# A change to a kernel

A Trainium2 kernel in Tile. Each change is traced through the code before it is run; then its result is given, and at the end why.

## The inputs

From the reference program:

~~~python
D_MODEL = 1024
BATCH = 1
SEQ = 1024
DEPTH = 1
DEC_BATCH = 8
DEC_SEQ = 8
PAST_LEN = 8192
PAGE_SIZE = 128
BRANCH_W = D_MODEL // 2
N_BRANCH = 4
HG_HEADS = 4
HG_DK = BRANCH_W // HG_HEADS
HG_DV = BRANCH_W // HG_HEADS
HG_CHUNK = 32
RW_HEAD = 64
RW_HEADS = BRANCH_W // RW_HEAD
RW_W_RANK = 64
RW_A_RANK = 64
RW_G_RANK = 128
RW_DECAY_SCALE = 0.606531
RW_GN_EPS = 64e-5
CF_WIDTH = 31
LRU_BLOCKS = 8
LRU_BW = BRANCH_W // LRU_BLOCKS
LRU_CONV = 4
LRU_C = 8.0
MLP_HIDDEN = 4 * D_MODEL
EPS = 1e-6
HG_COLS = 4 * BRANCH_W
RW_COLS = 3 * BRANCH_W + RW_W_RANK + RW_A_RANK + RW_G_RANK
CF_COLS = 2 * BRANCH_W
LRU_COLS = 2 * BRANCH_W
IN_COLS = HG_COLS + RW_COLS + CF_COLS + LRU_COLS
kernel_name = "hgrn2_rwkv7_conformer_rglru_parallel_decoder_step"
~~~

The reference program's inputs, by name, type and shape:

~~~text
x_prompt: float32 [1, 1024, 1024]
x_sample: float32 [8, 8, 1024]
state_hgrn: float32 [1, 8, 4, 128, 128]
state_rwkv: float32 [1, 8, 8, 64, 64]
state_rwkv_shift: float32 [1, 8, 1792]
state_conv: float32 [1, 8, 30, 512]
state_lru_h: float32 [1, 8, 512]
state_lru_conv: float32 [1, 8, 3, 512]
c_prompt: float32 [1, 1024]
c_sample: float32 [8, 1024]
ada_w: float32 [1, 1024, 6144]
ada_b: float32 [1, 6144]
norm_mix_g: float32 [1, 1024]
norm_mlp_g: float32 [1, 1024]
norm_final_g: float32 [1024]
w_in: float32 [1, 1024, 5888]
hg_lower: float32 [1, 512]
hg_norm_g: float32 [1, 512]
rw_mu: float32 [1, 1792]
rw_w0: float32 [1, 512]
rw_w_up: float32 [1, 64, 512]
rw_a0: float32 [1, 512]
rw_a_up: float32 [1, 64, 512]
rw_g_up: float32 [1, 128, 512]
rw_k_k: float32 [1, 512]
rw_k_a: float32 [1, 512]
rw_r_k: float32 [1, 512]
rw_ln_g: float32 [1, 512]
rw_ln_b: float32 [1, 512]
cf_dw: float32 [1, 31, 512]
cf_dw_b: float32 [1, 512]
cf_ln_g: float32 [1, 512]
cf_ln_b: float32 [1, 512]
lru_conv_w: float32 [1, 4, 512]
lru_conv_b: float32 [1, 512]
lru_wa: float32 [1, 8, 64, 64]
lru_ba: float32 [1, 512]
lru_wx: float32 [1, 8, 64, 64]
lru_bx: float32 [1, 512]
lru_lambda: float32 [1, 512]
w_branch: float32 [1, 4, 512, 1024]
w_gate: float32 [1, 1024, 4096]
b_gate: float32 [1, 4096]
w_out: float32 [1, 1024, 1024]
w_mlp1: float32 [1, 1024, 4096]
w_mlp2: float32 [1, 4096, 1024]
~~~

## The kernel

This version passes the check below. Parts that the changes do not touch are left out, as marked.

~~~python
from contextlib import ExitStack, nullcontext
import numpy as np
import concourse.bass as bass
import concourse.tile as tile
from concourse import mybir
from concourse._compat import with_exitstack
F32 = mybir.dt.float32
F32R = mybir.dt.float32r
I32 = mybir.dt.int32
U8 = mybir.dt.uint8
AF = mybir.ActivationFunctionType
OP = mybir.AluOpType
PSUM = bass.MemoryType.PSUM
DRAM = bass.MemoryType.DRAM
T = 1024
NS = 8
TS = 8
NT = T + NS * TS
# ... lines 19 to 24 stand in the diff
LN_EPS = 1e-5
_PV = [("hg_lower", 4), ("hg_norm_g", 4), ("rw_mu", 14), ("rw_w0", 4), ("rw_a0", 4), ("rw_k_k", 4), ("rw_k_a", 4),
       ("rw_r_k", 4), ("rw_ln_g", 4), ("rw_ln_b", 4), ("cf_dw", 124), ("cf_dw_b", 4), ("cf_ln_g", 4), ("cf_ln_b", 4),
       ("lru_conv_w", 16), ("lru_conv_b", 4), ("lru_ba", 4), ("lru_bx", 4), ("lru_lambda", 4), ("norm_mix_g", 8),
       ("norm_mlp_g", 8), ("norm_final_g", 8), ("b_gate", 32), ("ada_b", 48)]
PV = {}
_o = 0
for _n, _k in _PV:
    PV[_n] = _o
    _o += _k
NPV = _o
_CV = [("ident", 128), ("blk", 128), ("maskp", 128), ("masks", 128), ("bm", 8), ("sel", 16)]
# ... lines 37 to 43 left out
def _consts():
    c = np.zeros((128, NCV), np.float32)
    p = np.arange(128)
    def put(name, a):
        c[:, CV[name][0]:CV[name][0] + a.shape[1]] = a
# ... lines 49 to 58 left out
    for n, h in enumerate(HLV):
# ... lines 60 to 66 left out
def s3(a):
    return a.rearrange("p (s t) -> p s t", t=8)
class Net:
    def __init__(self, ctx, tc, A):
        self.ctx, self.tc, self.nc, self.A = ctx, tc, tc.nc, A
        self.slots = list(range(13))
    def act(self, out, in_, func=AF.Copy, bias=0.0, scale=1.0):
        return self.nc.scalar.activation(out, in_, func, bias=bias, scale=scale)
    def tt(self, out, a, b, op):
        return self.nc.vector.tensor_tensor(out, a, b, op=op)
    def stt(self, out, a, s, b, op0, op1):
        return self.nc.vector.scalar_tensor_tensor(out, a, s, b, op0=op0, op1=op1)
    def mm(self, out, lhsT, rhs, start=True, stop=True):
        return self.nc.tensor.matmul(out, lhsT, rhs, start=start, stop=stop, skip_group_check=True)
    def p(self, name, j=0):
        o = PV[name] + j
        return self.pv[:, o:o + 1]
    def c(self, name, rows=slice(0, 128)):
        a, b = CV[name]
        return self.cv[rows, a:b]
    def flat(self, name, slot):
        return self.fp.tile([128, 1120], F32, name=name, tag=f"f{self.slots[slot]}", bufs=1)
    def flat_b(self, name):
        return self.gp.tile([128, 1120], F32, name=name, tag="g")
    def base_pools(self):
# ... lines 92 to 101 stand in the diff
        nc.scalar.dma_start(self.cv, self.A["cv"])
        nc.scalar.dma_start(self.pv, self.A["pv"])
        self.ones = self.kp.tile([128, 128], F32, name="ones")
        nc.vector.memset(self.ones, 1.0)
        self.epst = self.kp.tile([128, 4], F32, name="epst")
        for i, e in enumerate((EPS, GN_EPS, LN_EPS)):
            nc.vector.memset(self.epst[:, i:i + 1], e)
        self.eps, self.gneps, self.lneps = (self.epst[:, i:i + 1] for i in range(3))
    def pmt(self, name="m"):
        return self.pm.tile([128, 512], F32, name=name, tag="m")
    def pgt(self, name="g"):
        return self.pg.tile([128, 512], F32, name=name, tag="pg")
    def weights(self, ap, prio=True):
        with self.tc.high_priority(offset=PRIO) if prio else nullcontext():
# ... lines 116 to 121 stand in the diff
    def products(self, ps, n0, n, W, X, k0, kt, nk=4):
        hi, lo = W
        xh, xl = X
        for k in range(k0, k0 + nk):
            i = k % 4
            a, b = xh(k)[:, n0:n0 + n], xl(k)[:, n0:n0 + n]
            self.mm(ps[:, :n], hi[:, i, :], a, start=k == 0, stop=False)
            self.mm(ps[:, :n], lo[:, i, :], a, start=False, stop=False)
            self.mm(ps[:, :n], hi[:, i, :], b, start=False, stop=k == kt - 1)
    def gemm(self, ap, kt, X, evac, chunks=CHUNKS):
        pss = [None] * len(chunks)
        for k0 in range(0, kt, 4):
            W = self.weights(ap[:, k0:k0 + 4, :])
            for i, (n0, n) in enumerate(chunks):
                if k0 == 0:
                    pss[i] = self.pgt("pg")
                self.products(pss[i], n0, n, W, X, k0, kt)
# ... lines 139 to 153 stand in the diff
            for (n0, n), pp in zip(CHUNKS, pss):
                for ps, W, (_, evac) in zip(pp, Ws, items):
                    self.products(ps, n0, n, W[k // 4], X, k, 8, 2)
                    if k == 6:
                        with self.tc.high_priority(offset=PRIO):
                            evac(ps, n0, n)
    def proj(self, mt, evac):
        self.gemm(self.A["w_in"][mt], KB8, self.H, evac)
    def split(self, hi, lo, src):
        self.act(hi, src)
        self.tt(lo, src, hi.bitcast(F32), OP.subtract)
    def log_table(self, after=()):
# ... lines 166 to 169 left out
    def lnp(self, out, ps, scale, eps):
        self.act(out, ps, AF.Ln, bias=eps, scale=scale)
    def exph(self, out):
        return self.act(out, out, AF.Exp, scale=-0.5)
# ... lines 174 to 176 left out
    def ada_init(self):
        nc = self.nc
        self.cs = self.kp.tile([128, KB8, 32], F32, name="cs")
        nc.scalar.dma_start(self.cs, self.A["cT"])
        self.act(self.cs, self.cs, AF.Silu)
        self.mod = self.kp.tile([128, 48, 9], F32, name="mod")
    def ada_chunk(self, n, pool, pieces):
        self.ada_sums(n, self.ada_parts(n, pool, pieces))
    def ada_parts(self, n, pool, pieces, sums=None, psum=None):
        nc = self.nc
        ps = (psum or self.pgt)("ada")
        w = KB8 // pieces
        for q in range(pieces):
            st = pool()
            nc.sync.dma_start(st, self.A["ada"][n][:, w * q:w * q + w, :])
            for i in range(w):
                k = w * q + i
                g = k % 4
                self.mm(ps[32 * g:32 * g + 32, :], self.cs[:, k, :], st[:, i, :], start=k < 4, stop=k >= 4)
        part = (sums or pool)()[:, 0, :]
        self.act(part, ps)
        return part
    def ada_sums(self, n, part, psum=None):
        p2 = (psum or self.pgt)("ada2")
        for m in range(4):
            self.mm(p2[:, m * 16:m * 16 + 16], part[:, m * 128:m * 128 + 128], self.c("sel"), start=m == 0)
        p2 = p2[:, :64].rearrange("p (a b) -> p a b", b=16)
        for m, o, w in ((0, 2 * n, 2), (2, 8 + 2 * n, 2)) if n < 4 else ((0, 4 * n, 4),):
            b = PV["ada_b"] + o
            self.tt(self.mod[:, o:o + w, :], p2[:, m:m + w, 0:9],
                    self.pv[:, b:b + w].unsqueeze(2).to_broadcast([128, w, 9]), OP.add)
    def scale_from(self, g, sc, k0=0, n=8):
        m = self.mod[:, sc * 8 + k0:sc * 8 + k0 + n, :]
        g = PV[g] + k0
        self.stt(m, m, 1.0, self.pv[:, g:g + n].unsqueeze(2).to_broadcast([128, n, 9]), OP.add, OP.mult)
    def modp(self, i, kb):
        return self.mod[:, i * 8 + kb, 0:1]
    def mods(self, i, kb):
        return self.mod[:, i * 8 + kb, 1:9].unsqueeze(2).to_broadcast([128, 8, 8])
    def sumsq(self, acc, x, tmp):
        if tmp is None:
            self.act(acc, x, AF.Square)
        else:
            self.act(tmp, x, AF.Square)
            self.tt(acc, acc, tmp, OP.add)
    def rms_finish(self, acc, out, chunks=CHUNKS):
        for n0, n in chunks:
            ps = self.pmt("rms")
            self.mm(ps[:, :n], self.ones, acc[:, n0:n0 + n])
            self.lnp(out[:, n0:n0 + n], ps[:, :n], 1.0 / D, self.eps)
            self.exph(out[:, n0:n0 + n])
    def split_mod(self, t, u, sc, sh, kb, hi, lo):
        q = s3(u)
        self.tt(q, s3(t), self.mods(sc, kb), OP.mult)
        self.tt(q, q, self.mods(sh, kb), OP.add)
        self.split(hi, lo, u)
    def rw_init(self):
        nc = self.nc
        kp = self.kp1
        self.shin = kp.tile([128, 14, 8], F32, name="shin")
        nc.scalar.dma_start(self.shin, self.A["st_shift"])
        self.shout = kp.tile([128, 14, 9], F32, name="shout")
        self.rdv = kp.tile([128, 22], F32, name="rdv")
        o, a = PV["rw_mu"], PV["rw_k_a"]
        nc.vector.tensor_scalar(self.rdv[:, 0:14], self.pv[:, o:o + 14], -1.0, 1.0, op0=OP.mult, op1=OP.add)
        nc.vector.tensor_scalar(self.rdv[:, 14:18], self.pv[:, a:a + 4], -1.0, 1.0, op0=OP.mult, op1=OP.add)
        self.rst64 = kp.tile([128, NT], U8, name="rst64")
        self.rst128 = kp.tile([128, NT], U8, name="rst128")
# ... lines 245 to 253 left out
    def rw_shift(self, *jobs, Ws=None):
        items = []
        for mt, out in jobs:
            i = mt - 16
            edge = self.rp.tile([128, 2], F32, name="edge", bufs=4)
            def evac(ps, n0, n, i=i, out=out, edge=edge):
                e = min(n, T - n0)
                mu, c = self.p("rw_mu", i), CHUNKS.index((n0, n))
                self.act(out[:, n0:n0 + n], ps[:, :n], AF.Identity, scale=self.rdv[:, i:i + 1])
                self.act(edge[:, c:c + 1] if e == n else self.shout[:, i, 0:1], ps[:, e - 1:e])
                o = out[:, n0 + 1:n0 + e]
                self.stt(o, ps[:, :e - 1], mu, o, OP.mult, OP.add)
                if c:
                    o = out[:, n0:n0 + 1]
                    self.stt(o, edge[:, c - 1:c], mu, o, OP.mult, OP.add)
                if e < n:
                    x, o = s3(ps[:, e:n]), s3(out[:, T:NT])
                    self.act(self.shout[:, i, 1:9], x[:, :, 7])
                    self.stt(o[:, :, 1:8], x[:, :, 0:7], mu, o[:, :, 1:8], OP.mult, OP.add)
                    self.stt(o[:, :, 0], self.shin[:, i, :], mu, o[:, :, 0], OP.mult, OP.add)
# ... lines 274 to 281 left out
        self.rw_shift((28, wd), (29, gd), Ws=Ws)
# ... lines 283 to 286 left out
    def small_mm(self, lhsT, rhs, evac, pool=None):
        for n0, n in CHUNKS:
# ... lines 289 to 291 left out
    def rw_block(self, j):
# ... lines 293 to 298 left out
        def pair(name, slot):
            return [self.flat(name + "0", slot)[:, :1024].rearrange("p (c a t) -> p c a t", a=2, t=64),
                    self.flat(name + "1", slot + 1)[:, :1024].rearrange("p (c a t) -> p c a t", a=2, t=64),
                    self.rp.tile([128, 1, 2, 64], F32, name=name + "s")]
        def parts(x):
            return x[:, 0:512], x[:, 512:1024], x[:, 1024:NT]
# ... lines 305 to 354 left out
        Gt.append(self.rp.tile([128, 1, 2, 128], F32, name="Gs"))
# ... lines 356 to 359 left out
        for c in range(0, 17, 4):
            w = min(4, 17 - c)
            pss = [self.pmt("G") for _ in range(2)]
# ... lines 363 to 371 left out
            g, u0, u1 = c // 4, 2 * c, 2 * c + 2 * w
# ... lines 373 to 426 left out
        py = None
        Hs = (slice(0, 64), slice(64, 128))
        Zc = lambda c, h: Gc(c)[64:128, h, 0:64]
        for c in [16] + list(range(16)):
            G = Gc(c)
# ... lines 432 to 461 left out
            else:
                pu, px = self.pmt("pus"), self.pmt("px")
# ... lines 464 to 487 left out
            if c % 8 == 0:
                py = self.py.tile([128, 512], F32, name="pyr", tag="py")
# ... lines 490 to 541 left out
    def hg_block(self, h):
# ... lines 543 to 561 left out
        acc = self.hp.tile([128, 9, 32], F32, name="hacc")
# ... lines 563 to 580 left out
        ev, od = slice(0, NT, 2), slice(1, NT, 2)
# ... lines 582 to 584 left out
        for hs in (64, 32, 16, 8, 4, 2):
# ... lines 586 to 588 left out
            X = self.flat("X", {64: 3, 32: 12, 16: 7, 8: 3, 4: 12, 2: 7}[hs])
            lo, hi = slice(0, hs), slice(hs, 2 * hs)
# ... lines 591 to 602 left out
            elif hs == 32:
# ... lines 604 to 608 left out
                for g in range(2):
                    R = slice(64 * g, 64 * g + 32)
# ... lines 611 to 613 left out
        for g in range(4):
            R = slice(32 * g, 32 * g + 32)
# ... lines 616 to 628 left out
        for sl, L in ((slice(0, 1024), 128), (slice(1024, NT), 8)):
# ... lines 630 to 637 left out
        for c0 in (0, 4, 8):
# ... lines 639 to 659 left out
            if c0 < 8:
                pss = self.pmt("hs")
# ... lines 662 to 694 left out
        sqt = self.flat("hsq", 3)
# ... lines 696 to 698 left out
        last = self.exph(rs_[:, :NT])
# ... lines 700 to 704 left out
    def cf_block(self, j):
# ... lines 706 to 710 left out
        st = self.cp.tile([128, 8, 30], F32, name="cst")
# ... lines 712 to 724 left out
        acc = self.flat_b("cacc")
        accs = acc[:, T:NT].rearrange("p (s t) -> p s t", t=8)
# ... lines 727 to 733 left out
    def cf_norm(self):
        nc = self.nc
        X = []
# ... lines 737 to 741 left out
        for n0, n in CHUNKS:
# ... lines 743 to 748 left out
            for j in range(4):
                s = self.lp.tile([128, 364], F32, name="gst", bufs=2)[:, :n]
                self.act(s, X[j][:, n0:n0 + n], AF.Square)
                self.mm(ps[:, :n], self.ones, s, start=j == 0, stop=j == 3)
            if n0 == 0:
                self.log_table()
            self.lnp(rs_[:, n0:n0 + n], ps[:, :n], 1.0 / 512, self.lneps)
        self.exph(rs_[:, :NT])
        for j in range(4):
            x = X[j][:, :NT]
            self.tt(x, x, rs_[:, :NT], OP.mult)
            self.act(x, x, AF.Silu, scale=self.p("cf_ln_g", j), bias=self.p("cf_ln_b", j))
            nc.gpsimd.dma_start(self.ysc[2][j], x)
    def lru_init(self):
        nc = self.nc
        kp = self.kp1
        self.lh = kp.tile([128, 4, 8], F32, name="lh")
        nc.scalar.dma_start(self.lh, self.A["st_lruh"])
        self.lc = kp.tile([128, 4, 8, 3], F32, name="lc")
        nc.scalar.dma_start(self.lc, self.A["st_lruc"])
        self.lho = kp.tile([128, 4, 9], F32, name="lho")
        self.lco = kp.tile([128, 4, 9, 3], F32, name="lco")
        self.lsp = kp.tile([128, 24], F32, name="lsp")
# ... lines 772 to 776 left out
        self.act(e, e, AF.Exp, scale=-1.0)
        ts(z, e, 2.0, None, op0=OP.add)
# ... lines 779 to 782 left out
        for n in range(23, 0, -2):
            self.tt(s, s, z2, OP.mult)
            ts(s, s, 1.0 / n, None, op0=OP.add)
        self.tt(s, s, z, OP.mult)
        self.stt(s, s, 2.0, m, OP.mult, OP.add)
# ... lines 788 to 791 left out
    def lru_block(self, j):
        nc = self.nc
        rp = self.flat_b("lrp")
        rs = rp[:, 3 + T:3 + T + 88].rearrange("p (s t) -> p s t", t=11)
        nc.gpsimd.memset(rp[:, 0:3], 0.0)
        nc.gpsimd.tensor_copy(rs[:, :, 0:3], self.lc[:, j])
        def ev_x(ps, n0, n):
            e = min(n, T - n0)
            self.act(rp[:, 3 + n0:3 + n0 + e], ps[:, :e])
# ... lines 801 to 808 left out
        nc.gpsimd.tensor_copy(self.lco[:, j, 0, :], rp[:, T:T + 3])
# ... lines 810 to 813 left out
        self.act(xc[:, 0:T], rp[:, 0:T], AF.Identity, scale=w(0), bias=self.p("lru_conv_b", j))
        self.act(xcs, rs[:, :, 0:8], AF.Identity, scale=w(0), bias=self.p("lru_conv_b", j))
        for i in range(1, 4):
            self.stt(xc[:, 0:T], rp[:, i:i + T], w(i), xc[:, 0:T], OP.mult, OP.add)
            self.stt(xcs, rs[:, :, i:i + 8], w(i), xcs, OP.mult, OP.add)
        rg, ig = self.flat_b("lrg"), self.flat_b("lig")
        self.small_mm(lw[:, 1, :], xc, lambda ps, n0, n: self.act(
            ig[:, n0:n0 + n], ps[:, :n], AF.Sigmoid, bias=self.p("lru_bx", j)), self.pgt)
        self.small_mm(lw[:, 0, :], xc, lambda ps, n0, n: self.act(
            rg[:, n0:n0 + n], ps[:, :n], AF.Sigmoid, bias=self.p("lru_ba", j)), self.pgt)
        self.tt(ig[:, :NT], ig[:, :NT], xc[:, :NT], OP.mult)
        th = xc
        self.act(th[:, :NT], rg[:, :NT], AF.Tanh, scale=self.sp_8[:, j:j + 1])
        e2 = self.flat_b("le2")
        self.act(e2[:, :NT], rg[:, :NT], AF.Exp, scale=self.sp_n16[:, j:j + 1])
        at = rg
        self.act(at[:, :NT], rg[:, :NT], AF.Exp, scale=self.sp_n8[:, j:j + 1])
        self.stt(e2[:, :NT], e2[:, :NT], 1.0, th[:, :NT], OP.add, OP.mult)
# ... lines 832 to 834 left out
        b0 = e2[:, T:NT].rearrange("p (s t) -> p s t", t=8)[:, :, 0]
        t8 = self.lp.tile([128, 8], F32, name="t8")
        self.tt(t8, a0, self.lh[:, j], OP.mult)
        self.tt(b0, b0, t8, OP.add)
        nc.vector.memset(a0, 0.0)
        hs = ig
        nc.vector.tensor_tensor_scan(hs[:, :NT], at[:, :NT], e2[:, :NT], 0.0, op0=OP.mult, op1=OP.add)
        nc.gpsimd.tensor_copy(self.lho[:, j, 0:1], hs[:, T - 1:T])
        nc.gpsimd.tensor_copy(self.lho[:, j, 1:9], hs[:, T:NT].rearrange("p (s t) -> p s t", t=8)[:, :, 7])
        self.tt(hs[:, :NT], hs[:, :NT], gl[:, :NT], OP.mult)
        nc.gpsimd.dma_start(self.ysc[3][j], hs[:, :NT])
# ... lines 846 to 851 stand in the diff
def trunk_kernel(ctx: ExitStack, tc: tile.TileContext, A):
    nc = tc.nc
    net = Net(ctx, tc, A)
    net.base_pools()
    net.ysc = [[net.dp.tile([128, NT], F32, name=f"y{b}_{j}") for j in range(4)] for b in range(4)]
    net.csc = [net.dp.tile([128, NT], F32, name=f"c{j}") for j in range(4)]
    with tc.high_priority(offset=3 * PRIO):
        net.ada_init()
    hctx = ExitStack()
    hpool = hctx.enter_context(tc.tile_pool(name="hpool", bufs=1, reuse_waits="tile"))
    Hh = [hpool.tile([128, NT], F32R, name=f"Hh{k}") for k in range(KB8)]
    Hl = [hpool.tile([128, NT], F32R, name=f"Hl{k}") for k in range(KB8)]
    net.H = (lambda k: Hh[k], lambda k: Hl[k])
    with tc.tile_pool(name="p0", bufs=1) as p0:
        adap = lambda: p0.tile([128, 1, 512], F32, name="adaw", tag="adaw", bufs=16)
        sums = lambda: p0.tile([128, 1, 512], F32, name="adas", tag="adas", bufs=2)
        def modulate(i, k):
            n0, n = CHUNKS[i]
            e = min(n, T - n0)
            x = X[k][:, n0:n0 + n]
            t = p0.tile([128, 364], F32, name="t", tag="t", bufs=8)[:, :n]
            hi, lo = Hh[k][:, n0:n0 + n], Hl[k][:, n0:n0 + n]
            if k % 2:
                net.act(hi[:, :e], x[:, :e], AF.Identity, scale=net.modp(1, k), bias=net.modp(0, k))
                nc.gpsimd.tensor_scalar(t[:, :e], x[:, :e], net.modp(1, k), net.modp(0, k), op0=OP.mult, op1=OP.add)
                net.tt(lo[:, :e], t[:, :e], hi[:, :e].bitcast(F32), OP.subtract)
            else:
                net.stt(t[:, :e], x[:, :e], net.modp(1, k), acc[:, n0:n0 + e], OP.mult, OP.mult)
                net.act(hi[:, :e], t[:, :e], AF.Identity, bias=net.modp(0, k))
                net.stt(lo[:, :e], t[:, :e], net.modp(0, k), hi[:, :e].bitcast(F32), OP.add, OP.subtract)
                if e < n:
                    net.tt(x[:, e:n], x[:, e:n], acc[:, T:NT], OP.mult)
            if e < n:
                net.split_mod(x[:, e:n], t[:, e:n], 1, 0, k, hi[:, e:n], lo[:, e:n])
        pyt = lambda name: net.py.tile([128, 512], F32, name=name, tag="py")
        pct = lambda name: net.pc.tile([128, 512], F32, name=name, tag="pc")
        with tc.high_priority(offset=2 * PRIO):
            X = [p0.tile([128, NT], F32, name=f"x{k}") for k in range(KB8)]
            for k in range(KB8):
                (nc.sync if k % 2 else nc.scalar).dma_start(X[k], A["xT"][k])
            acc = p0.tile([128, NT], F32, name="acc")
            net.log_table()
            for k in range(KB8):
                sq = p0.tile([128, NT], F32, name="sq", tag="sq", bufs=2)
                for n0, n in CHUNKS if k == 7 else ((0, NT),):
                    sl = slice(n0, n0 + n)
                    net.sumsq(acc[:, sl], X[k][:, sl], sq[:, sl] if k else None)
            net.rms_finish(acc, acc)
            for n0, n in CHUNKS:
                for k in range(1, KB8, 2):
                    nc.gpsimd.tensor_tensor(X[k][:, n0:n0 + n], X[k][:, n0:n0 + n], acc[:, n0:n0 + n], op=OP.mult)
            part = net.ada_parts(0, adap, 8, sums, pyt)
            Ws = [[net.weights(A["w_in"][mt][:, k0:k0 + 4, :], False) for k0 in (0, 4)] for mt in (28, 29)]
            for q in range(4):
                nxt = net.ada_parts(q + 1, adap, 8, sums, pyt) if q < 3 else None
                net.ada_sums(q, part, pct)
                net.scale_from("norm_mix_g", 1, 2 * q, 2)
                part = nxt
# ... lines 910 to 913 left out
    with ExitStack() as m:
        pool = lambda name, bufs=1: m.enter_context(tc.tile_pool(name=name, bufs=bufs, reuse_waits="tile"))
        net.kp1, net.hp, net.fp = pool("kp1"), pool("hp"), pool("fp")
        net.rp, net.cp, net.lp, net.gp = pool("rp"), pool("cp"), pool("lp"), pool("gp", NG)
# ... lines 918 to 920 left out
        net.rw_small(Ws)
        def gate_spill(b, mt):
            d = net.dp.tile([128, NT], F32, name=f"g{b}_{mt}")
            gsc[b, mt] = d
            def ev(ps, n0, n):
                t = net.lp.tile([128, 364], F32, name="gst", bufs=2)
                net.act(t[:, :n], ps[:, :n])
                nc.gpsimd.dma_start(d[:, n0:n0 + n], t[:, :n])
            net.gemm(A["w_gate"][b * 8 + mt], KB8, net.H, ev)
        spills = [(b, mt) for b in ORDER for mt in range(8)]
        adaw = lambda: net.flat_b("adaw")[:, :1024].rearrange("p (k m) -> p k m", m=512)
        fill = iter(spills)
        def filler(n):
            for _ in range(n):
                b, mt = next(fill)
                gate_spill(b, mt)
        ada = iter(range(4, 12))
        gens = {k: [f(j) for j in range(4)] for k, f in
                (("r", net.rw_block), ("h", net.hg_block), ("c", net.cf_block), ("l", net.lru_block))}
        steps = {**{k: lambda j, k=k: next(gens[k][j], None) for k in gens}, "n": lambda j: net.cf_norm(), "g": lambda j: filler(1), "a": lambda j: net.ada_chunk(next(ada), adaw, 4)}
        for j, order in enumerate(ROUNDS):
            for st in order:
                steps[st](j)
            net.slots = [net.slots[i] for i in (0, 5, 9, 2, 10, 7, 6, 4, 3, 1, 8, 11, 12)]
        assert not any(True for g in gens.values() for f in g for _ in f) and len(gsc) == len(spills) and next(ada, None) is None
# ... lines 946 to 949 left out
    hctx.close()
    mctx = ExitStack()
    merged = None
    with ExitStack() as m:
        mp = mctx.enter_context(tc.tile_pool(name="mp", bufs=1, reuse_waits="tile"))
        bp = m.enter_context(tc.tile_pool(name="bp", bufs=1, reuse_waits="tile"))
        ap, sp = (m.enter_context(tc.tile_pool(name=n, bufs=1, side="right", reuse_waits="tile")) for n in ("ap2", "sp2"))
        Mf = [mp.tile([128, NT], F32, name=f"M{k}") for k in range(KB8)]
        gates = []
        for bi, b in enumerate(ORDER):
            yh, yl = [], []
            for j in range(4):
                st = sp.tile([128, NT], F32, name="yst", tag="yst", bufs=2)
                nc.sync.dma_start(st, net.ysc[b][j])
                hi = (bp if bi % 2 else ap).tile([128, NT], F32R, name="yh", tag="yh", bufs=4)
                lo = (bp if bi % 2 else ap).tile([128, NT], F32R, name="yl", tag="yl", bufs=4)
                net.split(hi, lo, st)
                yh.append(hi)
                yl.append(lo)
            Y = (lambda k, yh=yh: yh[k], lambda k, yl=yl: yl[k])
            for mt in range(8):
                gt = mp.tile([128, NT], F32, name="gt", tag="gt", bufs=3)
                nc.sync.dma_start(gt, gsc[b, mt])
                gates.append(net.act(gt, gt, AF.Sigmoid, bias=net.p("b_gate", b * 8 + mt)))
                def ev(ps, n0, n):
                    sl = slice(n0, n0 + n)
                    if bi == 0:
                        net.tt(Mf[mt][:, sl], ps[:, :n], gt[:, sl], OP.mult)
                    else:
                        net.tt(gt[:, sl], ps[:, :n], gt[:, sl], OP.mult)
# ... lines 980 to 1076 stand in the diff
                        r, s = R[k][:, n0:n0 + n], rstd[:, n0:n0 + n]
                        if n0 + n < NT or k % 3 == 2:
                            net.act(r, r, AF.Copy, scale=net.p("norm_final_g", k))
                            nc.gpsimd.tensor_tensor(r, r, s, op=OP.mult)
# ... lines 1081 to 1086 stand in the diff
    a = {}
    x = np.concatenate([n["x_prompt"][0], n["x_sample"].reshape(64, D)], 0)
    a["xT"] = f(x.T.reshape(KB8, 128, NT))
    c = np.concatenate([n["c_prompt"], n["c_sample"]], 0)
    cp = np.zeros((128, KB8, 32), c.dtype)
    cp[:, :, :9] = c.T.reshape(KB8, 128, 9).transpose(1, 0, 2)
    a["cT"] = cp
    w = n["ada_w"][0]
    w = np.concatenate([w[:, :2048].reshape(D, 2, 4, 256).transpose(0, 2, 1, 3).reshape(D, 2048), w[:, 2048:]], 1)
    a["ada"] = f(w.reshape(KB8, 128, 12, 512).transpose(2, 1, 0, 3))
    def wt(w):
        K, M = w.shape
        return w.reshape(K // 128, 128, M // 128, 128).transpose(2, 1, 0, 3)
# ... lines 1100 to 1102 left out
    a["w_out"] = f(wt(n["w_out"][0]))
    a["w1"] = f(wt(n["w_mlp1"][0]))
    a["w2"] = f(np.stack([wt(n["w_mlp2"][0, g * 512:(g + 1) * 512]) for g in range(8)], 0))
    pv = np.zeros((128, NPV), np.float32)
    def put(name, v):
        v = v.reshape(-1, 128).T
        pv[:, PV[name]:PV[name] + v.shape[1]] = v
    for name, _ in _PV:
# ... lines 1111 to 1121 left out
    for t, name in enumerate(("lru_wa", "lru_wx")):
# ... lines 1123 to 1133 left out
_OUTS = {"y": (KB8, 128, NT), "o_hg": (4, 128, 9, 128), "o_rw": (4, 128, 9, 64), "o_shift": (128, 14, 9),
         "o_conv": (4, 128, 9, 30), "o_lruh": (128, 4, 9), "o_lruc": (128, 4, 9, 3)}
def _unpack(r):
    f = np.ascontiguousarray
    y = r["y"].reshape(D, NT).T
# ... lines 1139 to 1144 left out
    st = (hg, rw, sh, cv, lh, lc)
    return (f(y[None, :T]), f(y[T:].reshape(NS, TS, D))) + tuple(f(s[None, :1]) for s in st) + \
        tuple(f(s[None, 1:]) for s in st)
def kernel(**inputs):
# ... lines 1149 to 1153 left out
    A = {k: nc.dram_tensor(k, v.shape, mybir.dt.from_np(v.dtype), kind="ExternalInput").ap() for k, v in arrays.items()}
    for k, s in _OUTS.items():
        A[k] = nc.dram_tensor(k, s, F32, kind="ExternalOutput").ap()
# ... lines 1157 to 1160 left out
~~~

## The check

Each version is built for the chip and then run in the instruction-level simulator with its race detector on. The run must end, and the outputs must be finite and agree with the reference within bounds. A version can fail by a data race, a semaphore race, a deadlock, NaN or inf, wrong values, a read of memory that it has not written, or a refusal by the build. The simulator fills memory that was never written with NaN and refuses most reads of bytes that still belong to an earlier tile. Tile gives a tile its slot at its first write; tiles of one tag take their slots in the order in which the code first writes them, while other ready work may be reordered; a deadlock over slots is found when the kernel is built.

## Change 1, to the kernel above

~~~diff
--- before.py
+++ after.py
@@ -19,6 +19,10 @@
 D = 1024
 KB8 = D // 128
 CHUNKS = ((0, 364), (364, 362), (726, 362))
+HALF = NT // 2
+QU = HALF // 2
+HALVES = ((0, QU), (QU, QU)), ((HALF, QU), (HALF + QU, QU))
+QUARTERS = HALVES[0] + HALVES[1]
 DECAY = 0.606531
 EPS = 1e-6
 GN_EPS = 64e-5
@@ -92,10 +96,9 @@
         tc, nc, ctx = self.tc, self.nc, self.ctx
         self.kp = ctx.enter_context(tc.tile_pool(name="const", bufs=1))
         self.wp = ctx.enter_context(tc.tile_pool(name="wts", bufs=2))
-        self.pg = ctx.enter_context(tc.tile_pool(name="pg", bufs=3, space=PSUM))
-        self.pm = ctx.enter_context(tc.tile_pool(name="pm", bufs=3, space=PSUM))
-        self.pc = ctx.enter_context(tc.tile_pool(name="pc", bufs=1, space=PSUM))
-        self.py = ctx.enter_context(tc.tile_pool(name="py", bufs=1, space=PSUM))
+        self.stage = ExitStack()
+        psum = lambda name, bufs: self.stage.enter_context(tc.tile_pool(name=name, bufs=bufs, space=PSUM, reuse_waits="tile"))
+        self.py, self.pc, self.pm, self.pg = psum("py", 1), psum("pc", 1), psum("pm", 3), psum("pg", 3)
         self.dp = ctx.enter_context(tc.tile_pool(name="scr", bufs=1, space=DRAM))
         self.pv = self.kp.tile([128, NPV], F32, name="pv")
         self.cv = self.kp.tile([128, NCV], F32, name="cv")
@@ -116,6 +119,8 @@
             st = self.wp.tile([128, 4, 128], F32, name="wst", tag="wst", bufs=WST)
             hi = self.wp.tile([128, 4, 128], F32R, name="whi", tag="whi", bufs=WHI)
             lo = self.wp.tile([128, 4, 128], F32R, name="wlo", tag="wlo", bufs=WHI)
+            n = ap.shape[1]
+            st, hi, lo = st[:, :n, :], hi[:, :n, :], lo[:, :n, :]
             self.nc.sync.dma_start(st, ap)
             self.split(hi, lo, st)
         return hi, lo
@@ -139,15 +144,95 @@
                 if k0 + 4 == kt:
                     with self.tc.high_priority(offset=PRIO):
                         evac(pss[i], n0, n)
-    def gemm_cols(self, items, X):
-        Ws = [[self.weights(ap[:, k0:k0 + 4, :]) for k0 in (0, 4)] for ap, _ in items]
-        for n0, n in CHUNKS:
-            for W, (_, evac) in zip(Ws, items):
-                ps = self.pgt("pg")
-                for h in range(2):
-                    self.products(ps, n0, n, W[h], X, 4 * h, 8)
-                with self.tc.high_priority(offset=PRIO):
-                    evac(ps, n0, n)
+    def gemm_parts(self, parts, X, evac, chunks=CHUNKS):
+        pss = [None] * len(chunks)
+        xh, xl = X
+        for j, (ap, ks) in enumerate(parts):
+            hi, lo = self.weights(ap)
+            for i, (n0, n) in enumerate(chunks):
+                if j == 0:
+                    pss[i] = self.pgt("pg")
+                ps = pss[i]
+                for m, k in enumerate(ks):
+                    a, b = xh(k)[:, n0:n0 + n], xl(k)[:, n0:n0 + n]
+                    last = j == len(parts) - 1 and m == len(ks) - 1
+                    self.mm(ps[:, :n], hi[:, m, :], a, start=j == 0 and m == 0, stop=False)
+                    self.mm(ps[:, :n], lo[:, m, :], a, start=False, stop=False)
+                    self.mm(ps[:, :n], hi[:, m, :], b, start=False, stop=last)
+                if j == len(parts) - 1:
+                    with self.tc.high_priority(offset=PRIO):
+                        evac(ps, n0, n)
+    def seven_weights(self, aps):
+        with self.tc.high_priority(offset=PRIO):
+            n = iter(range(7))
+            def form(src):
+                pool = self.wp if next(n) < 4 else self.xw
+                bufs = 4 if pool is self.wp else 3
+                hi = pool.tile([128, 4, 128], F32R, name="whi", tag="whi", bufs=bufs)
+                lo = pool.tile([128, 4, 128], F32R, name="wlo", tag="wlo", bufs=bufs)
+                self.split(hi, lo, src)
+                return hi, lo
+            def block(ap, half):
+                st = self.wp.tile([128, 4, 128], F32, name="wst", tag="wst", bufs=WST)
+                self.nc.sync.dma_start(st, ap[:, 4 * half:4 * half + 4, :])
+                return st
+            def combined(a, b, op, out=None):
+                st = self.xw.tile([128, 4, 128], F32, name="wcm", tag="wcm", bufs=2) if out is None else out
+                self.tt(st, a, b, op)
+                return st
+            a11 = block(aps[0], 0)
+            W = {1: form(a11)}
+            a12 = block(aps[0], 1)
+            W[2] = form(a12)
+            a21 = block(aps[1], 0)
+            s3 = combined(a11, a21, OP.subtract)
+            a22 = block(aps[1], 1)
+            s1 = combined(a21, a22, OP.add, a21)
+            W[5] = form(s1)
+            s2 = combined(s1, a11, OP.subtract, a11)
+            W[6] = form(s2)
+            W[7] = form(s3)
+            W[4] = form(a22)
+            W[3] = form(combined(a12, s2, OP.subtract, a12))
+        return W
+    def product(self, ps, W, X, cs, start=True):
+        hi, lo = W
+        xh, xl = X
+        for c in cs:
+            for i in range(4):
+                self.mm(ps[:, c, :QU], hi[:, i, :], xh[c][i], start=start and i == 0, stop=False)
+                self.mm(ps[:, c, :QU], lo[:, i, :], xh[c][i], start=False, stop=False)
+                self.mm(ps[:, c, :QU], hi[:, i, :], xl[c][i], start=False, stop=i == 3)
+    def pqt(self, name):
+        return self.pq.tile([128, 2, 512], F32, name=name, tag="pq")
+    def seven(self, W, F, evac, cs):
+        pick = lambda t: t[:, cs[0]:cs[-1] + 1, :QU]
+        prio = lambda: self.tc.high_priority(offset=PRIO)
+        pa, pb = self.pqt("pa"), self.pqt("pb")
+        def kept():
+            with prio():
+                u = self.ev.tile([128, 2, QU], F32, name="u", tag="u", bufs=4)
+                self.act(pick(u), pick(pa))
+            return u
+        self.product(pa, W[1], F["B11"], cs)
+        u1 = kept()
+        self.product(pb, W[2], F["B21"], cs)
+        with prio():
+            evac(0, 0, pb, u1, pick)
+        pe, pc = self.pqt("pe"), self.pqt("pc")
+        self.product(pe, W[5], F["T1"], cs)
+        self.product(pa, W[6], F["T2"], cs, start=False)
+        u2 = kept()
+        self.product(pa, W[7], F["T3"], cs, start=False)
+        u3 = kept()
+        with prio():
+            evac(1, 1, pe, u3, pick)
+        self.product(pc, W[4], F["T4"], cs)
+        with prio():
+            evac(1, 0, pc, u3, pick)
+        self.product(pe, W[3], F["B22"], cs, start=False)
+        with prio():
+            evac(0, 1, pe, u2, pick)
     def gemm_first(self, items, Ws, X):
         pss = [[f("pg") for f in (self.pgt, self.pmt)] for _ in CHUNKS]
         for k in range(0, 8, 2):
@@ -846,6 +931,7 @@
 PRIO = 3000
 WST, WHI = 3, 4
 NG = 5
+NA = 9
 ROUNDS = ('rraggrggchcagllgghghh', 'rragrggchgcagllgghghh', 'rragrggchgcagllgghghh', 'rragrggchcgagllhgnghgh')
 ORDER = (3, 1, 2, 0)
 @with_exitstack
@@ -980,97 +1066,175 @@
                         net.tt(Mf[mt][:, sl], Mf[mt][:, sl], gt[:, sl], OP.add)
                 net.gemm(A["w_br"][b * 8 + mt], 4, Y, ev)
     net.log_table(gates)
-    rp = ctx.enter_context(tc.tile_pool(name="resid", bufs=1, side="right", reuse_waits="tile"))
-    R = [rp.tile([128, NT], F32, name=f"R{k}") for k in range(KB8)]
-    accs = rp.tile([128, NT], F32, name="accs")
-    def add_resid(ps, n0, n, mt, gi):
+    right = lambda st, name: st.enter_context(tc.tile_pool(name=name, bufs=1, side="right", reuse_waits="tile"))
+    left = lambda st, name: st.enter_context(tc.tile_pool(name=name, bufs=1, reuse_waits="tile"))
+    last, ractx = ExitStack(), ExitStack()
+    pools = right(last, "resb"), right(ractx, "resa")
+    RR = [[p.tile([128, KB8, HALF], F32, name="rh", tag="rh")] + [p.tile([128, HALF], F32, name=n) for n in ("accs", "rstd2")]
+          for p in reversed(pools)]
+    xsp = net.dp.tile([2, 128, KB8, HALF], F32, name="xsp")
+    def add_resid(r, n0, ps, n, mt, gi, fresh=False):
         e = min(n, T - n0)
-        r = R[mt]
-        net.stt(r[:, n0:n0 + e], ps[:, :e], net.modp(gi, mt), r[:, n0:n0 + e], OP.mult, OP.add)
+        if fresh:
+            net.act(r[:, :e], ps[:, :e], scale=net.modp(gi, mt))
+        else:
+            net.stt(r[:, :e], ps[:, :e], net.modp(gi, mt), r[:, :e], OP.mult, OP.add)
         if e < n:
-            t = net.kp.tile([128, 8, 8], F32, name="t64", tag="t64", bufs=2)
+            t = s3(r[:, e:n]) if fresh else net.kp.tile([128, 8, 8], F32, name="t64", tag="t64", bufs=2)
             net.tt(t, ps[:, e:n].rearrange("p (s t) -> p s t", t=8), net.mods(gi, mt), OP.mult)
-            net.tt(r[:, T:NT], r[:, T:NT], t.rearrange("p s t -> p (s t)"), OP.add)
-    def add_sq(n0, n, mt):
-        t = rp.tile([128, 364], F32, name="sqt", tag="sqt", bufs=2)[:, :n] if mt else None
-        net.sumsq(accs[:, n0:n0 + n], R[mt][:, n0:n0 + n], t)
+            if not fresh:
+                net.tt(r[:, e:n], r[:, e:n], t.rearrange("p s t -> p (s t)"), OP.add)
+    def add_sq(acc, r, mt, pool):
+        t = pool.tile([128, 364], F32, name="sqt", tag="sqt", bufs=2)[:, :r.shape[-1]] if mt else None
+        net.sumsq(acc, r, t)
+    def norm_terms(c, ps):
+        R, accs, rstd = RR[c]
+        for q in range(2):
+            sl = slice(q * QU, q * QU + QU)
+            net.mm(ps[q], net.ones, accs[:, sl])
+            net.lnp(rstd[:, sl], ps[q], 1.0 / D, net.eps)
+            net.exph(rstd[:, sl])
+    fctx = ExitStack()
+    def column_forms(c):
+        R, accs, rstd = RR[c]
+        e = T - HALF if c else HALF
+        def normed(k):
+            r = R[:, k, :]
+            net.stt(r[:, :e], r[:, :e], net.modp(4, k), rstd[:, :e], OP.mult, OP.mult)
+            net.act(r[:, :e], r[:, :e], AF.Identity, bias=net.modp(3, k))
+        def split_form(f, i, src):
+            net.split(F[f][0][c][i], F[f][1][c][i], src)
+        if c:
+            q = R[:, :, e:]
+            net.tt(q, q, rstd[:, e:].unsqueeze(1).to_broadcast([128, KB8, HALF - e]), OP.mult)
+            for j, op in ((4, OP.mult), (3, OP.add)):
+                m = net.mod[:, 8 * j:8 * j + 8, 1:9].unsqueeze(3).to_broadcast([128, KB8, 8, 8])
+                x = q.rearrange("p k (s t) -> p k s t", t=8)
+                net.tt(x, x, m, op)
+        part = lambda k, h: R[:, k, h * QU:h * QU + QU]
+        for f, o in (("B11", 0), ("B21", 4)):
+            for i in range(4):
+                normed(i + o)
+                split_form(f, i, part(i + o, 0))
+        for f, out, a, b in (("T1", (0, 0), (0, 1), (0, 0)), ("T2", (0, 0), (4, 1), (0, 0)),
+                             ("T3", (0, 1), (4, 1), (0, 1)), ("T4", (4, 0), (4, 0), (0, 0))):
+            for i in range(4):
+                net.tt(part(i + out[0], out[1]), part(i + a[0], a[1]), part(i + b[0], b[1]), OP.subtract)
+                split_form(f, i, part(i + out[0], out[1]))
+        for i in range(4):
+            split_form("B22", i, part(i + 4, 1))
     with ExitStack() as m:
-        op_ = m.enter_context(tc.tile_pool(name="op", bufs=1, reuse_waits="tile"))
-        Mh = [op_.tile([128, NT], F32R, name=f"Mh{k}") for k in range(KB8)]
-        Ml = [op_.tile([128, NT], F32R, name=f"Ml{k}") for k in range(KB8)]
-        for n0, n in CHUNKS:
+        op_ = left(m, "op")
+        M = [[[op_.tile([128, HALF], F32R, name=f"M{p}{k}") for k in range(KB8)] for p in "hl"] for _ in range(2)]
+        for half in range(2):
             for k in range(KB8):
-                sl = slice(n0, n0 + n)
-                net.split(Mh[k][:, sl], Ml[k][:, sl], Mf[k][:, sl])
-        for k in range(KB8):
-            nc.sync.dma_start(R[k], A["xT"][k])
-        for mt in range(8):
+                net.split(M[half][0][k], M[half][1][k], Mf[k][:, half * HALF:half * HALF + HALF])
+        for half in range(2):
+            for k in range(KB8):
+                nc.sync.dma_start(RR[half][0][:, k, :], A["xT"][k][:, half * HALF:half * HALF + HALF])
+        for half in range(2):
+            R, accs, rstd = RR[half]
+            for mt in range(8):
+                def ev(ps, n0, n):
+                    r = R[:, mt, n0:n0 + n]
+                    add_resid(r, half * HALF + n0, ps, n, mt, 2)
+                    add_sq(accs[:, n0:n0 + n], r, mt, op_)
+                net.gemm(A["w_out"][mt], KB8, (lambda k: M[half][0][k], lambda k: M[half][1][k]), ev, HALVES[0])
+                nc.gpsimd.dma_start(xsp[half][:, mt, :], R[:, mt, :])
+            if half == 0:
+                norm_terms(0, [net.pmt("rms")[:, :QU] for _ in range(2)])
+    mctx.close()
+    fpool = left(fctx, "forms")
+    F = {f: [[None] * 2 for _ in "hl"] for f in ("B11", "B21", "T1", "T2", "T3", "T4", "B22")}
+    for c in range(2):
+        for f in F:
+            for p in range(2):
+                F[f][p][c] = [fpool.tile([128, QU], F32R, name=f"{f}{'hl'[p]}{c}{i}") for i in range(4)]
+    net.xw = left(fctx, "xw")
+    column_forms(0)
+    net.stage.close()
+    with tc.tile_pool(name="pq", bufs=4, space=PSUM, reuse_waits="tile") as net.pq:
+        with tc.high_priority(offset=2 * PRIO):
+            ps = net.pqt("rms")
+            norm_terms(1, [ps[:, q, :QU] for q in range(2)])
+            column_forms(1)
+        ractx.close()
+        asc = [net.dp.tile([32, 128, NT], F32R, name=f"a{p}") for p in "hl"]
+        with ExitStack() as m:
+            net.ev = right(m, "ev")
+            half2 = lambda name, dt: net.ev.tile([128, 2, QU], dt, name=name, tag=name, bufs=2)
+            def evac(j):
+                def f(row, half, ps, u, pick):
+                    x, hi, lo = half2("x", F32), half2("ah", F32R), half2("al", F32R)
+                    px = pick(x)
+                    net.tt(px, pick(ps), pick(u), OP.add)
+                    net.act(px, px, AF.Relu)
+                    net.act(px, px, AF.Square)
+                    net.split(pick(hi), pick(lo), px)
+                    for d, t in zip(asc, (hi, lo)):
+                        d = d[2 * j + row].rearrange("p (c h n) -> p c h n", h=2, n=QU)[:, :, half, :]
+                        nc.gpsimd.dma_start(pick(d), pick(t))
+                return f
+            for j in range(16):
+                W = net.seven_weights((A["w1"][2 * j], A["w1"][2 * j + 1]))
+                for cs in ((0,), (1,)) if j == 0 else ((0, 1),):
+                    net.seven(W, F, evac(j), cs)
+                if j == 8:
+                    KK = pools[0].tile([128, 8, HALF], F32R, name="KK", tag="rh")
+                    for p in range(2):
+                        for i in range(2):
+                            for h in range(2):
+                                nc.sync.dma_start(KK[:, 4 * p + 2 * i + h, :].bitcast(F32),
+                                                  asc[p][i][:, h * HALF:h * HALF + HALF].bitcast(F32))
+    fctx.close()
+    with ExitStack() as m:
+        rp = right(last, "resid")
+        psum = lambda name, bufs: m.enter_context(tc.tile_pool(name=name, bufs=bufs, space=PSUM, reuse_waits="tile"))
+        net.pg, net.pm = psum("pg2", 5), psum("pm2", 3)
+        R = [rp.tile([128, NT], F32, name=f"R{k}") for k in range(KB8)]
+        accs = rp.tile([128, NT], F32, name="accs")
+        rstd = rp.tile([128, NT], F32, name="rstd3")
+        ap_ = left(m, "ap")
+        GROUPS = ((0, 1), (2, 3, 4, 5, 6, 7), tuple(range(8, 16)), tuple(range(16, 24)), (24, 25, 26, 27), (28, 29, 30, 31))
+        def parts(ks, mt):
+            out = []
+            for g in sorted({k // 4 for k in ks}):
+                own = [k for k in ks if k // 4 == g]
+                out.append((A["w2"][g, mt][:, own[0] % 4:own[-1] % 4 + 1, :], own))
+            return out
+        class Kept:
+            def __init__(self, i):
+                self.i = i
+            def __getitem__(self, key):
+                h = key[1].start // HALF
+                return KK[:, self.i + h, key[1].start - h * HALF:key[1].stop - h * HALF]
+        for gi, ks in enumerate(GROUPS):
+            Xs = {}
+            for k in ks:
+                if gi == 0:
+                    Xs[k] = Kept(2 * k), Kept(4 + 2 * k)
+                else:
+                    t = [ap_.tile([128, NT], F32R, name=f"a{p}", tag=f"a{p}", bufs=NA) for p in "hl"]
+                    for x, d in zip(t, asc):
+                        nc.sync.dma_start(x.bitcast(F32), d[k].bitcast(F32))
+                    Xs[k] = t
+            Y = (lambda k: Xs[k][0], lambda k: Xs[k][1])
             def ev(ps, n0, n):
-                add_resid(ps, n0, n, mt, 2)
-                add_sq(n0, n, mt)
-            net.gemm(A["w_out"][mt], KB8, (lambda k: Mh[k], lambda k: Ml[k]), ev)
-    mctx.close()
-    h2p = ctx.enter_context(tc.tile_pool(name="h2", bufs=1, reuse_waits="tile"))
-    Gh = [h2p.tile([128, NT], F32R, name=f"Gh{k}") for k in range(KB8)]
-    Gl = [h2p.tile([128, NT], F32R, name=f"Gl{k}") for k in range(KB8)]
-    with ExitStack() as m:
-        op_ = m.enter_context(tc.tile_pool(name="op2", bufs=1, side="right", reuse_waits="tile"))
-        rstd = op_.tile([128, NT], F32, name="rstd2")
-        net.rms_finish(accs, rstd)
-        for n0, n in CHUNKS:
-            e = min(n, T - n0)
-            for k in range(KB8):
-                u = op_.tile([128, 364], F32, name="u", tag="u", bufs=6)[:, :n]
-                r, hi, lo = R[k][:, n0:n0 + n], Gh[k][:, n0:n0 + n], Gl[k][:, n0:n0 + n]
-                if k % 2:
-                    nc.gpsimd.tensor_tensor(u[:, :e], r[:, :e], rstd[:, n0:n0 + e], op=OP.mult)
-                    net.act(hi[:, :e], u[:, :e], AF.Identity, scale=net.modp(4, k), bias=net.modp(3, k))
-                    nc.gpsimd.tensor_scalar(u[:, :e], u[:, :e], net.modp(4, k), net.modp(3, k), op0=OP.mult, op1=OP.add)
-                    net.tt(lo[:, :e], u[:, :e], hi[:, :e].bitcast(F32), OP.subtract)
-                else:
-                    net.stt(u[:, :e], r[:, :e], net.modp(4, k), rstd[:, n0:n0 + e], OP.mult, OP.mult)
-                    net.act(hi[:, :e], u[:, :e], AF.Identity, bias=net.modp(3, k))
-                    net.stt(lo[:, :e], u[:, :e], net.modp(3, k), hi[:, :e].bitcast(F32), OP.add, OP.subtract)
-                if e < n:
-                    net.tt(u[:, e:n], r[:, e:n], rstd[:, T:NT], OP.mult)
-                    net.split_mod(u[:, e:n], u[:, e:n], 4, 3, k, hi[:, e:n], lo[:, e:n])
-    with ExitStack() as m:
-        ap_ = m.enter_context(tc.tile_pool(name="ap", bufs=1, reuse_waits="tile"))
-        X2 = (lambda k: Gh[k], lambda k: Gl[k])
-        for g in range(8):
-            ah, al = [], []
-            def first(i):
-                hi = ap_.tile([128, NT], F32R, name="ah", tag="ah", bufs=5)
-                lo = ap_.tile([128, NT], F32R, name="al", tag="al", bufs=5)
-                ah.append(hi)
-                al.append(lo)
-                def ev(ps, n0, n):
-                    sl = slice(n0, n0 + n)
-                    r = ap_.tile([128, 364], F32, name="rl", tag="rl", bufs=3)
-                    net.act(r[:, :n], ps[:, :n], AF.Relu)
-                    net.act(hi[:, sl], r[:, :n], AF.Square)
-                    net.tt(r[:, :n], r[:, :n], r[:, :n], OP.mult)
-                    net.tt(lo[:, sl], r[:, :n], hi[:, sl].bitcast(F32), OP.subtract)
-                return A["w1"][g * 4 + i], ev
-            i0 = 0
-            if g == 0:
-                net.gemm_cols([first(i) for i in range(2)], X2)
-                i0 = 2
-            for i in range(i0, 4):
-                w, ev = first(i)
-                net.gemm(w, KB8, X2, ev)
-            Y = (lambda k, ah=ah: ah[k], lambda k, al=al: al[k])
-            if g < 7:
+                add_resid(R[mt][:, n0:n0 + n], n0, ps, n, mt, 5, gi == 0)
+                if gi == len(GROUPS) - 1:
+                    add_sq(accs[:, n0:n0 + n], R[mt][:, n0:n0 + n], mt, ap_)
+            if gi < len(GROUPS) - 1:
                 for mt in range(8):
-                    net.gemm(A["w2"][g, mt], 4, Y, lambda ps, n0, n: add_resid(ps, n0, n, mt, 5))
+                    net.gemm_parts(parts(ks, mt), Y, ev, QUARTERS if gi == 0 else CHUNKS)
+                    if gi == 1:
+                        x = ap_.tile([128, NT], F32, name="xr", tag="xr", bufs=1)
+                        for h in range(2):
+                            nc.sync.dma_start(x[:, h * HALF:h * HALF + HALF], xsp[h][:, mt, :])
+                        net.tt(R[mt], R[mt], x, OP.add)
                 continue
-            rstd = ap_.tile([128, NT], F32, name="rstd3")
             for cs in (CHUNKS[:2], CHUNKS[2:]):
                 for mt in range(8):
-                    def ev(ps, n0, n):
-                        add_resid(ps, n0, n, mt, 5)
-                        add_sq(n0, n, mt)
-                    net.gemm(A["w2"][g, mt], 4, Y, ev, cs)
+                    net.gemm_parts(parts(ks, mt), Y, ev, cs)
                 net.rms_finish(accs, rstd, cs)
                 for n0, n in cs:
                     for k in range(KB8):
@@ -1081,6 +1245,7 @@
                         else:
                             net.stt(r, r, net.p("norm_final_g", k), s, OP.mult, OP.mult)
                         (nc.sync if k % 2 else nc.scalar).dma_start(A["y"][k][:, n0:n0 + n], r)
+    last.close()
 def _pack(i):
     n = {k: np.asarray(v) for k, v in i.items()}
     f = np.ascontiguousarray
~~~

### Trace

1. The diff in order.
- Constants: HALF = 544, QU = 272, with the quarters (0,272), (272,272), (544,272), (816,272).
- `base_pools`: the PSUM pools move to `self.stage`, with 1+1+3+3 = 8 banks.
- `weights`: its tiles are sliced to `ap.shape[1]`.
- `gemm_cols` goes; `gemm_parts`, `seven_weights`, `product`, `pqt` and `seven` arrive (tags `wst`, `whi`, `wlo`, `wcm`, `pq`, `u`).
- `NA = 9` is added.
- Residual: right pools `resb` and `resa`, scratch `xsp`, and `norm_terms` and `column_forms`.
- First MLP product: pools `forms`, `xw`, `pq` and `ev`, scratch `asc`, and `KK`.
- Second MLP product: pools `pg2` and `pm2`, groups of `w2`, and the closing norm.

2. PSUM first. `net.stage.close()` releases all 8 banks before `pq` opens. A `pq` tile is [128, 2, 512] fp32, which is 4 KiB or two banks; four of them take 8 banks. A matmul writes `ps[:, c, :QU]`, 272 columns inside bank c, and so stays in one bank. `pg2` 5 + `pm2` 3 = 8. The counts fit.

3. Is the seven-product algebra right? `column_forms` writes T1 = B12−B11, T2 = B22−T1 and T3 = B22−B12, and its "T4" is B21−T2. `seven_weights` gives S3 = a11−a21, S1 = a21+a22, S2 = S1−a11 and W[3] = a12−S2. In `seven`, `pa` holds M1 (u1), then M1+M6 (u2), then plus M7 (u3). C11 = pb+u1 and C22 = M5+u3. C21 = u3 + A22(B21−T2), where the reversed sign makes the plus correct. C12 = M5+M3+u2. The in-place order in R also holds: T1 overwrites B11 after its split, and `part(i+4, 1)` is still B22 when split last. This closes as correct.

4. Accumulation in `pa`: `product(pa, W[6], ..., start=False)` adds to columns whose bits W[1]'s matmuls set. Each bank c has its own first matmul with `start`, so one bank's clear, which by the Trainium skill's PSUM page covers a whole 2 KiB bank, does not reach the other. Closes.

5. `column_forms(1)`: e = 1024−544 = 480, so q is 64 columns = 8 sequences × 8. `normed` covers columns 0:480 and q the rest. `rstd` is written whole by the two quarters of `norm_terms(1)` before it is used. Closes.

6. `asc` and `KK`. `evac(j)` writes row `2*j+row`, columns c·544 + half·272 + n. `KK` reads rows 0 and 1, which come from j = 0, at j = 8; `KK[4p+2i+h]` matches `Kept(2*k)` and `Kept(4+2*k)`. Its tag `rh` in `resb` takes the slot of RR[1], whose last reads are in `column_forms(1)` and the `xsp` stores. The gpsimd stores go float32r to float32r, which the skill's DMA page counts as a cast and allows on the GpSimd queue; the sync loads are bitcast to F32 on both sides. Closes.

7. Slots of tag `whi`. `form` sends the first four (W1, W2, W5, W6) to `wp` with 4 buffers and the last three (W7, W4, W3) to `xw` with 3. That is seven for seven. The next j can refill each after its product ends, and `product` uses them in the order 1, 2, 5, 6, 7, 4, 3, which is the order of forming. Closes. The `pq` tiles are first written in the order pa, pb, pe, pc, the order of the slots, and each is freed by its evacuation. Closes.

8. Slots of tag `wst`. `block` asks for `self.wp.tile(..., name="wst", tag="wst", bufs=WST)`, and the context line of the diff keeps `WST, WHI = 3, 4`. In one call of `seven_weights` four blocks are written, in the order a11, a12, a21, a22. Can a22 get one of three slots?
- Trip j = 0: the earlier `wst` tiles of `weights` are freed by their splits. a11 takes one slot, a12 a second, a21 the third.
- a22's first write is its `dma_start`. It needs one of the three to be released, which happens after that tile's last accessor.
- a11 is read by `form(a11)` and by `s3`, then by `s2 = combined(s1, a11, OP.subtract, a11)`, which writes into it, and then by `form(s2)`. So its release waits on s1.
- a12 is last used by `form(combined(a12, s2, OP.subtract, a12))`, which needs s2 and hence s1.
- a21 is used by `s1 = combined(a21, a22, OP.add, a21)` itself, and after that by `form(s1)` and `s2`.
- s1 reads a22.

9. Does some other path break the ring? The only tile that spares a `wst` slot is s3, which goes to `wcm` in `xw`; s1, s2 and S4 write in place and give nothing back. `high_priority` alters order among ready work only, and reordering cannot help, since s1 cannot run before a22 holds data. The wait is: a22's DMA → release of a11, a12 or a21 → s1 → a22's DMA. The same happens for every j, and already in the first call. The ring is closed.

10. Remaining places, briefly. SBUF while both residual pools and the forms are open: forms 112 × 1088 = 121,856 bytes, `wts` 11 × 2048 = 22,528, `xw` 8 × 2048 = 16,384, the two residual pools 2 × 21,760 = 43,520. That is 204,288. Constants printed: pv 1,288, the printed cv columns 2,144, ones 512, epst 16, cs 1,024, mod 1,728, t64 512, in all 7,224, giving 211,512 against about 212,992 usable. Any padding is left out, so the total is not settled here. It is near the limit but not shown to exceed it.

11. In the last part, `parts` slices `w2` by `own[0] % 4:own[-1] % 4 + 1`, so ks (0,1) give 0:2, and (2..7) give 2:4 and 0:4. Group 0 writes R with `fresh`; group 1 adds `xsp`. The largest group holds 8 activation tiles against `NA = 9`. These close.

12. Weighing. The ring over the three `wst` slots is certain on every schedule, since four source blocks must be live together at s1. It should be met while the kernel is built, when the slots are assigned. The only rival is the tight SBUF total, which the printed lines do not show to fail. The forecast is a deadlock over slots in `seven_weights`.

Verdict before the run: it deadlocks (chance of passing: 4 in 100).

### Result

The version deadlocked.

~~~text
DeadlockException: Deadlock detected!
Tile wst_17516 (needed by I-17517, InstDMACopy from kernel.py::177) is waiting for a slot of tag 'wst' (without tag= or offset=, a tile's tag is its name) of pool 'wts' (bufs=3); all of that tag's slots are held by wst_17500, wst_17506, wst_17512.
If the tiles on a line above must be live at the same time, raise bufs= for their tag or give some of them another tag.
  line 1322, in kernel: with _tile.TileContext(nc, schedule_with_timeline_sim=True) as tc:
~~~

## Trying a fix

Steps 8 and 9 found this: wst_17516 is a22, and wst_17500, wst_17506 and wst_17512 are a11, a12 and a21 in the three slots. One block must sit elsewhere; a12 fits the second `wcm` buffer, which avoids the space `WST = 4` adds to step 10's total.

~~~diff
--- before.py
+++ after.py
@@ -183,5 +183,6 @@
             a11 = block(aps[0], 0)
             W = {1: form(a11)}
-            a12 = block(aps[0], 1)
+            a12 = self.xw.tile([128, 4, 128], F32, name="wcm", tag="wcm", bufs=2)
+            self.nc.sync.dma_start(a12, aps[0][:, 4:8, :])
             W[2] = form(a12)
             a21 = block(aps[1], 0)
~~~

Only a11, a21 and a22 now share the three `wst` slots, so s1 gets its data. In `wcm`, a12 and s3 take the two buffers; the next trip's pair waits only on the splits into W[7] and W[3], which need nothing from that later trip. No space is added. The risk left is the unsettled SBUF total and any later fault in the second half, which the build had not reached. Chance of passing: 80 in 100.

The patched version passed the check.

The pass confirms that the slots suffice and that no fault appears behind the deadlock; the patched version was not run on a chip. The patch cures the fault. It gives up the spare `wcm` buffer, so the next trip's a12 and s3 wait for this trip's. "One block must sit elsewhere" is too strong: by the same count, a12 loaded after s2, into the slot that a21 leaves, would also do, though that order was not run.

## Why change 1 failed

The rule is the check's own: a tile gets its slot at its first write, so blocks of one tag that are live together need as many buffers. Before the change, tag `wst` served only `weights`, which loads one block per call and frees it with the split into `hi` and `lo`. No later instruction held one block while it waited for another.

On a chip. The build stops while the instructions are being ordered, so no program exists and nothing reaches a chip.

The trace in hindsight. Step 8 decided it, with step 9 closing the ring, and the results bear out both.

Step 11 is false in "The largest group holds 8 activation tiles": the groups of 8 hold 8 tiles in each of two tags, 16 in all; its comparison with `NA = 9` per tag still holds.

Step 10 left the SBUF total open because of left-out padding. The patched version settles it: a12 uses a `wcm` buffer that step 10 had already counted among the 8 tiles of `xw`, so the total is the same, and that version passed. The deadlock stopped the build before steps 2 to 7 could be tested by a run; the patched version built, ran and passed with those lines unchanged.

To carry over. When a change loads several blocks under one tag, count the earlier blocks whose last use waits, directly or through other instructions, for the newest block's data. Add the newest block itself, and compare that count with the tag's `bufs`.
